# A change to a kernel

A Trainium2 kernel in raw Bass. Each change is traced through the code before it is run; then its result is given, and at the end why.

## The inputs

From the reference program:

~~~python
D_MODEL = 1024
BATCH = 1
SEQ = 256
DEPTH = 2
SC_GROUPS = 8
SC_WIDTH = 512
SC_WIDTH_CONV = 3
CF_GROUPS = 8
CF_WIDTH = 512
CF_WIDTH_CONV = 31
EV_IN = 3 * SC_WIDTH + 2 * CF_WIDTH
EV_OUT_IN = SC_WIDTH + CF_WIDTH
LRU_HEADS = 8
LRU_WIDTH = 512
LRU_BLOCK = LRU_WIDTH // LRU_HEADS
LRU_CONV = 4
LRU_C = 8.0
DIL_PATTERNS = ((128, 1), (512, 4), (2048, 16))
N_DIL_GROUPS = len(DIL_PATTERNS)
DIL_HEADS = 4
DIL_HEAD_DIM = 64
DIL_OUT = DIL_HEADS * DIL_HEAD_DIM
DIL_QKV = N_DIL_GROUPS * DIL_OUT
ATTN_BLOCK = 128
OD_IN = 2 * LRU_WIDTH + 3 * DIL_QKV
OD_OUT_IN = LRU_WIDTH + DIL_OUT
D_FF = 2816
FFN_CONV = 3
N_EVEN = (DEPTH + 1) // 2
N_ODD = DEPTH // 2
EPS = 1e-6
MIX_WIDTH = D_MODEL
POOL_WIDTH = MIX_WIDTH // 2
POOL_WINDOWS = (2, 4, 8, 16)
POOL_GROUPS = len(POOL_WINDOWS)
POOL_GC = POOL_WIDTH // POOL_GROUPS
N_HEADS = 4
QK_NOPE = 128
QK_ROPE = 64
V_HEAD = 128
QK_HEAD = QK_NOPE + QK_ROPE
MLA_WIDTH = N_HEADS * V_HEAD
Q_LORA = 384
KV_LORA = 256
Q_BLOCK = 128
def setup_inputs(seed=0):
    out = dict(first_inputs(seed))
    for name, value in second_inputs(seed + 1).items():
        if name != "x":
            out[name + "_2"] = value
    return out
def setup_inputs(seed=0):
    import zlib
    import numpy as np
    out = dict(_drawn_inputs(seed))
    spreads = {}
    factors = {'ev_cf_conv_b': 4.728,
     'ev_cf_ln_b': 8.0,
     'od_lru_conv_b': 3.863,
     'od_lru_ba': 32.679,
     'od_lru_bx': 8.0,
     'od_q_norm_g': 8.0,
     'od_k_norm_g': 8.0,
     'ffn_conv_b': 8.0,
     'ada_b_2': 6.86,
     'ffn1_norm_2': 8.0,
     'mix_norm_2': 6.043,
     'pool_scale_2': 6.293,
     'q_a_norm_2': 8.0,
     'kv_a_norm_2': 8.0,
     'ffn2_norm_2': 8.0}
    for name, (base, spread) in spreads.items():
        noise = np.random.default_rng([zlib.crc32(name.encode()), seed]).standard_normal(out[name].shape)
        drawn = base * np.exp(spread * noise) if base else spread * noise
        out[name] = __import__('jax').numpy.asarray(drawn.astype(out[name].dtype))
    for name, factor in factors.items():
        out[name] = (out[name] * factor).astype(out[name].dtype)
    return out
~~~

## The kernel

This version passes the check below. Parts that the changes do not touch are left out, as marked.

~~~python
from contextlib import ExitStack
import concourse.bass as bass
from concourse import mybir
F32 = mybir.dt.float32
F32R = mybir.dt.float32r
BF16 = mybir.dt.bfloat16
I32 = mybir.dt.int32
ALU = mybir.AluOpType
ACT = mybir.ActivationFunctionType
AX = mybir.AxisListType
P = 128
D = 1024
S = 256
KD = D // P
F = 2816
FB = 256
# ... lines 17 to 26 stand in the diff
LRU = 512
QKV = 768
QH, HN, HR, HV = 4, 128, 64, 128
def param_rows():
    r = []
    for l in range(2):
        r.append((f"mixn{l}", "mix_norm_g", (l,), 8))
        r.append((f"ffnn{l}", "ffn_norm_g", (l,), 8))
    r.append(("scw", "ev_sc_conv_w", (0,), 12))
    r.append(("cfb", "ev_cf_conv_b", (0,), 4))
    r.append(("lng", "ev_cf_ln_g", (0,), 4))
    r.append(("lnb", "ev_cf_ln_b", (0,), 4))
    r.append(("lcw", "od_lru_conv_w", (0,), 16))
    r.append(("lcb", "od_lru_conv_b", (0,), 4))
    r.append(("lba", "od_lru_ba", (0,), 4))
    r.append(("lbx", "od_lru_bx", (0,), 4))
    r.append(("lam", "od_lru_lam", (0,), 4))
    r.append(("c", "c_2", (), 8))
# ... lines 45 to 61 left out
def place_params():
    cols, groups, used = {}, [[]], 0
    order = sorted(param_rows(), key=lambda e: -e[3])
# ... lines 65 to 77 left out
def const_layout():
    at = 0
# ... lines 80 to 144 left out
FFNS = ["ffn0", "ffn1", "fa0", "fb0", "fa1", "fb1"]
UNIT_SIZE = {}
for _l in range(2):
    UNIT_SIZE[U0[f"w_in{_l}"] + 2] = KD * 192
    UNIT_SIZE[U0[f"q_b{_l}"]] = UNIT_SIZE[U0[f"q_b{_l}"] + 1] = 3 * 384
# ... lines 150 to 154 left out
FILL, _n = {}, 0
for _name, _k in ([("mix0", 4), ("y_ev", 4), ("ffn0", 4), ("mix1", 4), ("y_od", 3), ("ffn1", 4)]
                  + [(f"{_s}{_l}", _k) for _l in range(2) for _s, _k in
                     (("fa", 4), ("w", 4), ("cqn", 1), ("yw", 4), ("fb", 4))]):
# ... lines 159 to 179 stand in the diff
    parts, rest = [], TWO_PI
    for _ in range(3):
        e = math.floor(math.log2(rest)) - 7
        part = math.floor(rest / 2.0 ** e) * 2.0 ** e
        parts.append(part)
        rest -= part
    return parts + [rest]
def build(nc, A, const, out):
    ctx = ExitStack()
    with ctx:
# ... lines 190 to 193 left out
        raw = sb("raw", [P, RAW, UNIT])
        wh = sb("wh", [P, SPL, UNIT], F32R)
        wl = sb("wl", [P, SPL, UNIT], F32R)
        ada = sb("ada", [P, ADA_RING, KD, P])
# ... lines 198 to 202 left out
        WK = sb("WK", [P, 4608])
# ... lines 204 to 206 left out
        MOD = sb("MOD", [P, N_ADA])
# ... lines 208 to 210 left out
        CA = sb("CA", [P, KD])
# ... lines 212 to 220 left out
        def bank(i, a=0, n=512, rows=slice(0, P)):
            return PS[rows, i, a:a + n]
# ... lines 223 to 237 left out
        raw_in = [sem(f"raw_in{i}") for i in range(RAW)]
        hi_done = sem("hi_done")
        split_done = sem("split_done")
        w_used = sem("w_used")
        ada_in = [sem(f"ada_in{i}") for i in range(ADA_RING)]
        ada_used = sem("ada_used")
        ada_out = sem("ada_out")
# ... lines 245 to 250 left out
        hh_ready, h_ready = sem("hh_ready"), sem("h_ready")
# ... lines 252 to 267 left out
        def dilated_rounds():
            out = []
            for r, (b, heads) in enumerate(((0, (0, 1, 2, 3)), (1, (0, 1)), (1, (2, 3)))):
                nk = b + 1
                w = 3 * nk * P
                sc, va = [], []
                for i, h in enumerate(heads):
                    half = slice(64 * (h % 2), 64 * (h % 2) + 64)
                    chain = []
                    for g in range(3):
# ... lines 278 to 281 left out
                        for kb in range(nk):
                            v = Z[:, OD["V"] + kb * QKV + (4 * g + h) * 64:][:, 0:64]
                            chain.append((v, (i * w) // P + g * nk + kb))
                    va.append((PS[half, 7, (h // 2) * P:(h // 2 + 1) * P], chain))
                sc.sort(key=lambda e: (e[0] // w) % 2)
                m = mask[:, :, P:2 * P] if b == 0 else mask
                out.append({"b": b, "heads": heads, "w": w, "s": 0, "ns": 3, "pt": 3, "o": 7, "scores": sc,
                            "values": va, "S": (r % 2) * 1536, "PT": 3072, "scale": 1.0,
                            "masks": [(0, 3 * nk * P, m)]})
            return out
        def latent_rounds():
            out = []
            for b in range(NB):
                nk = b + 1
                w = nk * P
                sc, va = [], []
                for h in range(QH):
                    half = slice(64 * (h % 2), 64 * (h % 2) + 64)
                    sc.append((h * w, [
# ... lines 301 to 310 stand in the diff
        def parts_of(n):
            c = UNIT_SIZE.get(n, UNIT)
            src = raw[:, n % RAW, 0:c]
            if n - U0["q_b0"] not in (0, 1) and n - U0["q_b1"] not in (0, 1):
                return [(lambda w: w[:, n % SPL, 0:c], src)]
            src = src.rearrange("p (k h c) -> p k h c", k=3, h=2)
            def place(a, m):
                return lambda w: w[:, n % SPL, 0:c].rearrange("p (k n) -> p k n", k=3)[:, :, a:a + 2 * m].rearrange(
                    "p k (h c) -> p k h c", h=2)
            return [(place(0, HN), src[:, :, :, 0:HN]), (place(2 * HN, HR), src[:, :, :, HN:HN + HR])]
        block = ctx.enter_context(nc.Block())
        @block.sync
        def _(sp):
            sp.dma_start(Z[:, 0:2048].rearrange("p (b d) -> p b d", b=NB),
# ... lines 325 to 331 stand in the diff
                w = w.rearrange("(k p) n -> p k n", p=P)
                k = w.shape[1]
                for i, pair in enumerate(order):
                    c = min(256, width - 256 * pair)
                    load(n0 + i, w[:, :, 256 * pair:256 * pair + c], lambda s: s.rearrange("p (k n) -> p k n", k=k))
            def load_ffn(n0, gate, up, down):
                gate, up = (w.rearrange("(k p) n -> p k n", p=P) for w in (gate, up))
                down = down.rearrange("(j k p) n -> p j k n", k=2, p=P)
                def wide(n, w, j, off=0):
                    load(n, w[:, :, bass.ds(j * FB, FB)], lambda s: s.rearrange("p (k n) -> p k n", k=KD), off)
                def tall(n, j, off=0):
                    load(n, down[:, bass.ds(j, 1), :, :], lambda s: s.rearrange("p (j k n) -> p j k n", j=1, k=2), off)
                wide(n0, gate, 0)
                wide(n0 + 1, up, 0)
                with sp.Fori(0, 5) as i:
# ... lines 347 to 368 left out
            for b in range(NB):
                sp.wait_ge(ev("o_sb"), 2 * (b + 1))
                sp.dma_start(out[0].rearrange("(b p) d -> b p d", p=P)[b],
                             Z[:, b * D:(b + 1) * D]).then_inc(o_done, 16)
            sp.wait_ge(o_done, 16 * NB)
        @block.gpsimd
        def _(pool):
# ... lines 376 to 384 left out
            def unit(l, s, m, free):
                if free is not None:
                    pool.wait_ge(ada_used, free)
                pool.dma_start(ada[:, s], aw[:, l, :, bass.ds(m * P, P)]).then_inc(ada_in[s], 16)
            for s in range(ADA_RING):
                unit(0, s, s, None)
            for l in range(2):
                with pool.Fori(1 - l, 72 // ADA_RING) as i:
                    for s in range(ADA_RING):
                        unit(l, s, ADA_RING * i + s, ADA_RING * i + (72 * l + s - ADA_RING + 1))
            for l in range(2):
                pool.wait_ge(ev("lru_gates") if l == 0 else ev("pool_full"), 4 if l == 0 else 1)
                pool.dma_start(PW[:], A["pool_w_2"][l].rearrange("g c d -> c g d")).then_inc(aux_in[1 + l], 16)
        @block.tensor
# ... lines 399 to 445 stand in the diff
                                       lambda p, k: w(p, k, 0, 256), k_tiles)
# ... lines 447 to 467 stand in the diff
                    pe.wait_ge(fl_ready, j + (fb + 1))
                    for m in range(KD):
                        last = product(bank(m // 2, (m % 2) * S, S), lambda p, k: w(p, k, m * P, P),
                                       lambda p, k: F[p][:, par, k, :], 2, first=False)
                        if ends and m in (1, 3, 5):
                            last.then_inc(acc, 1)
# ... lines 474 to 483 stand in the diff
                        wide(n0 + 2 + 3 * b, 5 - b, i)
# ... lines 485 to 496 stand in the diff
                    rd = rounds[r]
                    if r and rd["s"] == rounds[r - 1]["s"]:
                        pe.wait_ge(ev(st + "_masked"), l * R + r)
                    flat = banks(rd["s"], rd["ns"])
                    for at, (dst, parts) in enumerate(rd["scores"]):
                        if at == len(rd["scores"]) // 2:
                            last.then_inc(ev(st + "_even"), 1)
                            pe.wait_ge(ev(st + "_even"), l * R + r + 1)
                        for i, (q, k) in enumerate(parts):
                            last = mm(flat[:, dst:dst + k.shape[1]], lhsT=q, rhs=k, start=i == 0,
                                      stop=i == len(parts) - 1)
                    last.then_inc(ev(st + "_scores"), 1)
                def turn(r):
                    rd = rounds[r]
                    pe.wait_ge(ev(st + "_probs"), l * R + r + 1)
                    if r and rd["pt"] == rounds[r - 1]["pt"]:
                        pe.wait_ge(ev(st + "_turned"), l * R + r)
                    flat = banks(rd["pt"], rd["ns"])
# ... lines 515 to 518 left out
                def values(r):
                    rd = rounds[r]
                    pe.wait_ge(ev(st + "_turned"), l * R + r + 1)
                    if r and rd["o"] == rounds[r - 1]["o"]:
                        pe.wait_ge(ev(st + "_taken"), l * R + r)
                    for dst, chain in rd["values"]:
                        for i, (v, c) in enumerate(chain):
                            last = mm(dst, lhsT=v, rhs=WK[:, rd["PT"] + c * P:rd["PT"] + (c + 1) * P],
                                      start=i == 0, stop=i == len(chain) - 1)
                    last.then_inc(ev(st + "_o"), 1)
                return scores, turn, values
# ... lines 530 to 543 left out
            norm("mix0")
            for u in range(10):
# ... lines 546 to 552 stand in the diff
            last.then_inc(ev("ln_sum"), 1)
            pe.wait_ge(ev("ln_sq"), 1)
# ... lines 555 to 560 stand in the diff
            ffn(0, "ffn0")
            norm("mix1")
            def qk_stat(i):
# ... lines 564 to 566 left out
                mm(bank(7), lhsT=cn("headones"), rhs=WK[:, (i % 2) * 512:(i % 2 + 1) * 512],
                   start=True, stop=True).then_inc(ev("qk_stat"), 1)
            for u in range(13):
                if u >= 4:
                    pe.wait_ge(z_out, 10 + u - 3)
                project(U0["od_in"] + u, u % 4, fill="mix1" if u == 0 else None, token=u >= 10)
                if u in (3, 4):
                    pe.wait_ge(aux_in[0], 16 * 16)
                    for t in (2 * u - 6, 2 * u - 5):
# ... lines 576 to 578 left out
                        mm(bank(4 + t % 2, 0, S), lhsT=PW[:, t, :], rhs=T[:, t, :], start=True, stop=True)
                        mm(bank(4 + t % 2, S, S), lhsT=PX[:, t, :], rhs=T[:, t, :], start=True,
# ... lines 581 to 583 left out
            rounds = dilated_rounds()
            scores, turn, values = attend("dil", 0, rounds)
# ... lines 586 to 594 stand in the diff
            values(1)
            turn(2)
            values(2)
            for u in range(4):
                project(U0["od_out"] + u, u, k_tiles=6, fill="y_od" if u == 0 else None)
            norm("ffn1")
            ffn(1, "ffn1")
            for l in range(2):
                norm(f"fa{l}")
                ffn(2 + 2 * l, f"fa{l}")
                norm(f"w{l}")
                n0 = U0[f"w_in{l}"]
                for u in range(5):
                    project(n0 + u, u, fill=f"w{l}" if u == 0 else None, narrow=64 if u == 2 else P)
                    if u == 3:
                        pe.wait_ge(ev("mq_sq"), 3 * l + 3)
                        for a, c, k in ((0, 0, 3), (3, S, 2)):
                            for t in range(k):
                                last = mm(bank(7, c, S), lhsT=cn("ones"), rhs=cols(WK, 0, 5)[:, a + t, :],
# ... lines 614 to 620 stand in the diff
                        pe.wait_ge(h_ready, FILL[f"cqn{l}"] + 1)
                    hq = lambda p, k: H[p][:, k, :]
                    for a in range(2):
                        product(bank(2 * i, a * S, S), lambda p, k: w(p, k, P * a, P), hq, 3)
                    last = product(bank(1, i * S, S), lambda p, k: w(p, k, 2 * P, P), hq, 3)
                    last.then_inc(w_used, 1)
                w = weights(U0[f"kv_b{l}"], 2)
                pe.wait_ge(ev("pool_in"), 2 * l + 2)
                for h in range(QH):
                    last = product(bank(3 + h // 2, (h % 2) * S, S), lambda p, k: w(p, k, 256 * h, P),
                                   lambda p, k: H[p][:, 3 + k, :], 2)
                last.then_inc(ev("kn_full"), 1)
                for b in range(NB):
                    last = product(bank(5 + 2 * b), lambda p, k: H[p][:, 3 + k, b * P:(b + 1) * P],
# ... lines 635 to 641 stand in the diff
                mm(bank(0, S, S), lhsT=cn("krrot", 64), rhs=Z[0:64, ML["KX"]:ML["KX"] + S], start=True,
                   stop=True).then_inc(ev("rot_full"), 1)
                pe.wait_ge(aux_in[1 + l], 16)
                pe.wait_ge(ev("pool_diff"), 4 * l + 4)
                for g in range(4):
                    last = mm(bank(1 + g // 2, (g % 2) * S, S), lhsT=PW[:, g, :],
# ... lines 648 to 650 left out
                scores, turn, values = attend("mla", l, rounds)
                pe.wait_ge(ev("rope"), l + 1)
                pe.wait_ge(ev("v_out"), 2 * l + 2)
                pe.wait_ge(ev("kn_out"), l + 1)
# ... lines 655 to 663 stand in the diff
                norm(f"fb{l}")
                ffn(3 + 2 * l, f"fb{l}")
# ... lines 666 to 674 left out
        def _(act):
            A_ = act.activation
            act.dma_start(CN[:], const).then_inc(const_in, 16)
            for name, src, index, rows in param_rows():
# ... lines 679 to 682 left out
                dst = WK[r:r + rows, g * P:(g + 1) * P]
                if name in ("qng", "kng"):
                    for h in range(2):
                        act.dma_start(dst[:, 64 * h:64 * h + 64], v.unsqueeze(0)).then_inc(par_in, 16)
# ... lines 687 to 689 left out
                act.dma_start(dst, v.rearrange("(t p) -> t p", p=P)).then_inc(par_in, 16)
            act.dma_start(RS[:, S:2 * S].bitcast(I32), A["positions_2"].to_broadcast([P, S])).then_inc(pos_in, 16)
# ... lines 692 to 700 stand in the diff
            def norm(name, shift=None, deferred=None):
                v = NORMS.index(name)
                for i in range(4):
                    act.wait_ge(x_ready, 4 * v + i + 1)
                    A_(cols(WK, 0, KD)[:, 2 * i:2 * i + 2, :], X[:, 2 * i:2 * i + 2, :], ACT.Square).then_inc(sq_ready, 1)
# ... lines 706 to 709 left out
                for c in range(4):
                    act.wait_ge(t_ready, 4 * v + c + 1)
                    if shift is None:
                        A_(HH[:, 2 * c:2 * c + 2, :], T[:, 2 * c:2 * c + 2, :], ACT.Copy).then_inc(hh_ready, 1)
                    else:
                        for t in (2 * c, 2 * c + 1):
                            last = A_(HH[:, t, :], T[:, t, :], ACT.Identity, bias=MOD[:, shift + t:shift + t + 1])
                        last.then_inc(hh_ready, 1)
                if deferred is not None:
                    hi(deferred)
            def fill(chunks, ready):
                for c in range(chunks):
                    ready(c)
                    A_(HH[:, 2 * c:2 * c + 2, :], T[:, 2 * c:2 * c + 2, :], ACT.Copy).then_inc(hh_ready, 1)
            def out_units(n0):
                for u in range(3):
                    hi(n0 + u + 3)
            def ffn(f):
                n0, fb, conv = U0[FFNS[f]], f * NFB, f < 2
# ... lines 729 to 735 stand in the diff
                        for m in range(2):
                            c = PCOL[f"fcw{f}"] + 2 * 22 + m
                            b = PCOL[f"fcb{f}"] + m
                            last = A_(C[:, m * S:(m + 1) * S], bank(gate, m * S, S), ACT.Identity,
                                      scale=PR[:, bass.ds(2 * j + c, 1)], bias=PR[:, bass.ds(2 * j + b, 1)])
# ... lines 741 to 743 left out
                    hi(ng + 3, off)
                    if conv:
                        act.wait_ge(g_tap, 4 * j + (4 * fb + 4))
                        A_(C, C, ACT.Silu).then_inc(g_act, 1)
                    hi(nu + 3, off)
# ... lines 749 to 751 left out
                    if nd is not None:
                        hi(nd + 3, off)
# ... lines 754 to 784 left out
            A_(CA[:], pc("c", 0, 8), ACT.Silu).then_inc(ev("silu_c"), 1)
# ... lines 786 to 788 left out
            for u in range(8):
                act.wait_ge(w_used, n0 + u + 1)
# ... lines 791 to 814 left out
            def ready(c):
                if c < 2:
                    act.wait_ge(ev("y_sc"), 2 * c + 2)
                else:
                    act.wait_ge(ev("y_cf"), 2 * c - 2)
# ... lines 820 to 837 left out
            for u in range(13):
                act.wait_ge(w_used, n0 + u + 1)
# ... lines 840 to 887 left out
            def ready(c):
                if c < 2:
                    act.wait_ge(ev("y_lru"), 2 * c + 2)
                else:
                    act.wait_ge(ev("dil_taken"), 3)
# ... lines 893 to 896 left out
            for l in range(2):
# ... lines 898 to 902 left out
                for u in range(5):
                    act.wait_ge(w_used, n0 + u + 1)
# ... lines 905 to 920 left out
                A_(HH[:, 0:5, :].rearrange("p t s -> p (t s)"), Z[:, 0:1280], ACT.Copy).then_inc(hh_ready, 1)
                nq = U0[f"q_b{l}"]
                act.wait_ge(w_used, nq + 1)
                A_(Z[:, ML["QN"]:ML["QN"] + 512], bank(0), ACT.Copy).then_inc(ev("q_out"), 1)
                hi(nq + 3)
                act.wait_ge(w_used, nq + 2)
# ... lines 927 to 929 left out
                act.wait_ge(w_used, nq + 3)
# ... lines 931 to 945 left out
                def ready(c):
                    if c < 2:
                        act.wait_ge(ev("y_pool"), 4 * l + 2 * c + 2)
                    else:
                        act.wait_ge(ev("mla_taken"), 2 * l + 2)
                fill(4, ready)
# ... lines 952 to 961 left out
        def _(dve):
            own = Steps(dve, dv)
            tt, ts, stt = dve.tensor_tensor, dve.tensor_scalar, dve.scalar_tensor_tensor
# ... lines 965 to 979 stand in the diff
                    dve.wait_ge(x_ready, 4 * v + t // 2 + 1)
                    own.mark(ts(T[:, t, :], X[:, t, :], gain(t), None, ALU.mult))
# ... lines 982 to 985 left out
                def chunk(c):
                    t = T[:, 2 * c:2 * c + 2, :]
                    tt(t, t, over(RS[:, 0:S], 2), ALU.mult).then_inc(t_ready, 1)
                def rest(c):
                    dve.wait_ge(hh_ready, FILL[name] + c + 1)
                    dve.wait_ge(t_ready, 4 * v + c + 1)
                    if shift is None:
                        tt(HL[:, 2 * c:2 * c + 2, :], T[:, 2 * c:2 * c + 2, :], HH[:, 2 * c:2 * c + 2, :].bitcast(F32),
                           ALU.subtract).then_inc(h_ready, 1)
                    else:
                        for t in (2 * c, 2 * c + 1):
                            last = stt(HL[:, t, :], T[:, t, :], MOD[:, shift + t:shift + t + 1],
                                       HH[:, t, :].bitcast(F32), ALU.add, ALU.subtract)
                        last.then_inc(h_ready, 1)
# ... lines 1000 to 1008 left out
                chunk(3)
                rest(2)
# ... lines 1011 to 1017 stand in the diff
                    ready(c)
                    dve.wait_ge(hh_ready, FILL[name] + c + 1)
                    tt(HL[:, 2 * c:2 * c + 2, :], T[:, 2 * c:2 * c + 2, :], HH[:, 2 * c:2 * c + 2, :].bitcast(F32),
                       ALU.subtract).then_inc(h_ready, 1)
            def residual(i, gate):
                if gate is None:
                    x = X[:, 2 * i:2 * i + 2, :]
                    tt(x, pairs(bank(i)), x, ALU.add).then_inc(x_ready, 1)
                    return
                for t in (2 * i, 2 * i + 1):
                    last = stt(X[:, t, :], bank(i, (t % 2) * S, S), gate(t), X[:, t, :], ALU.mult, ALU.add)
                last.then_inc(x_ready, 1)
            def out_units(n0, gate=None):
                for u in range(4):
                    dve.wait_ge(w_used, n0 + u + 1)
                    residual(u, gate)
                    if u < 3:
# ... lines 1035 to 1043 stand in the diff
                    if conv:
                        dve.wait_ge(g_first, j + (fb + 1))
                        for k in (1, 0):
                            d = 2 - k
                            for m in range(2):
                                w = PCOL[f"fcw{f}"] + k * 22 + m
                                if k == 0:
                                    dve.wait_ge(g_tap, 4 * j + (4 * fb + m + 1))
                                stt(C[:, m * S + d:(m + 1) * S], bank(4 + par, m * S, S - d),
                                    PR[:, bass.ds(2 * j + w, 1)], C[:, m * S + d:(m + 1) * S],
# ... lines 1054 to 1060 stand in the diff
                    tt(FL[:, par].rearrange("p t s -> p (t s)"), G, FH[:, par].rearrange("p t s -> p (t s)").bitcast(F32),
# ... lines 1062 to 1071 stand in the diff
                    for b in range(2):
                        part(2 * i + (1 + b), 1 - b, n0 + 2 + 3 * b, n0 + 3 + 3 * b, n0 + 4 + 3 * b, i)
                if last:
                    for b in range(2):
                        part(9 + b, 1 - b, n0 + 26 + 3 * b, n0 + 27 + 3 * b, n0 + 28 + 3 * b)
                for i in range(4):
                    if i < 3:
                        dve.wait_ge(acc, 3 * f + i + 1)
                    else:
                        dve.wait_ge(w_used, n0 + 33)
                    residual(i, gate)
            def attention(st, l, rounds):
                R = len(rounds)
                def masked(r):
                    rd = rounds[r]
                    n, w = len(rd["heads"]), rd["w"]
# ... lines 1088 to 1185 left out
            dve.wait_ge(w_used, n0 + 10)
            own.wait(padded)
            SP_ = cols(Z, EV["P"], 4, 2 + S)
            for i in range(2):
                tt(SP_[:, 2 * i:2 * i + 2, 2:], pairs(bank(2 + i)), pairs(Z[:, EV["C"] + 512 * i:][:, 0:512]),
# ... lines 1191 to 1194 left out
            for k in range(3):
                for t in range(4):
                    w = pc("scw", 4 * k + t)
                    if k == 0:
                        marks.append(own.mark(ts(C[:, t, :], SP_[:, t, 0:S], w, None, ALU.mult)))
                    else:
                        own.wait(marks[4 * (k - 1) + t])
                        marks.append(own.mark(stt(C[:, t, :], SP_[:, t, k:k + S], w, C[:, t, :], ALU.mult, ALU.add)))
# ... lines 1203 to 1209 stand in the diff
            def ready(c):
                if c < 2:
                    dve.wait_ge(ev("y_sc"), 2 * c + 2)
                else:
                    dve.wait_ge(ev("y_cf"), 2 * c - 2)
            dve.wait_ge(ev("ln_diff"), 1)
            dve.wait_ge(ev("ln_root"), 1)
# ... lines 1217 to 1222 stand in the diff
            norm("mix1", lambda t: pc("mixn1", t), deferred=U0["od_in"] + 2)
            n0 = U0["od_in"]
            XP = cols(Z, OD["X"], 4, 3 + S)
            own.mark(dve.memset(XP[:, :, 0:3], 0.0))
            for i, name in enumerate(("lba", "lbx")):
# ... lines 1228 to 1233 left out
            own.link(ts(z, e, 2.0, None, ALU.add))
            own.link(dve.reciprocal(z, z))
            own.link(tt(z, z, e, ALU.mult))
            own.link(tt(z2, z, z, ALU.mult))
            own.link(ts(p, z2, 1.0 / 15, 1.0 / 13, ALU.mult, ALU.add))
# ... lines 1239 to 1296 left out
            for t in range(4):
                tt(T[:, t, :], SQ[:, t * S:(t + 1) * S], cols(Z, OD["G"], 4)[:, t, :], ALU.mult).then_inc(ev("y_lru"), 1)
# ... lines 1299 to 1311 left out
            ada_read("att")
            def ready(c):
                if c < 2:
                    dve.wait_ge(ev("y_lru"), 2 * c + 2)
                else:
                    dve.wait_ge(ev("dil_taken"), 3)
            fill("y_od", 3, ready)
            out_units(U0["od_out"])
            norm("ffn1", lambda t: pc("ffnn1", t), deferred=U0["ffn1"] + 2)
# ... lines 1321 to 1327 stand in the diff
                for i in range(2):
                    own.mark(ts(HG[:, 2 * l + i, :], MOD[:, m0 + 16 + 48 * i:m0 + 24 + 48 * i], 0.5, None, ALU.mult))
# ... lines 1330 to 1332 left out
                norm(f"fa{l}", gain(0), shift=m0, deferred=U0[f"fa{l}"] + 2)
# ... lines 1334 to 1336 left out
                UP = cols(Z, ML["U"], 4, 16 + S)
                own.mark(dve.memset(UP[:, :, 0:16], 0.0))
                for u in range(4):
                    lo(n0 + u + 3)
# ... lines 1341 to 1347 left out
                dve.wait_ge(hh_ready, FILL[f"cqn{l}"] + 1)
                dve.wait_ge(ev("mq_normed"), 5 * l + 5)
                tt(HL[:, 0:5, :].rearrange("p t s -> p (t s)"), Z[:, 0:1280],
                   HH[:, 0:5, :].rearrange("p t s -> p (t s)").bitcast(F32), ALU.subtract).then_inc(h_ready, 1)
# ... lines 1352 to 1354 left out
                WA, WB = cols(WK, 0, 4, 16 + S), cols(WK, 1088, 4, 16 + S)
                src, dst, other = UP, WA, WB
                for g in range(4):
# ... lines 1358 to 1360 left out
                    src, dst, other = dst, other, dst
# ... lines 1362 to 1381 left out
                tt(KR, KR, WK[:, 512:768], ALU.add).then_inc(ev("rope"), 1)
                dve.wait_ge(ev("kn_full"), l + 1)
                dve.tensor_copy(Z[:, ML["KN"]:ML["KN"] + 1024], banks(3, 2)).then_inc(ev("kn_out"), 1)
                lo(n0 + 10)
# ... lines 1386 to 1390 left out
                masked, probs = attention("mla", l, rounds)
# ... lines 1392 to 1395 left out
                def ready(c):
                    if c < 2:
                        dve.wait_ge(ev("y_pool"), 4 * l + 2 * c + 2)
# ... lines 1399 to 1404 stand in the diff
            norm("final", lambda t: pc("fin", t))
INS = ["x", "mix_norm_g", "ffn_norm_g", "ev_w_in", "ev_sc_conv_w", "ev_cf_conv_w", "ev_cf_conv_b", "ev_cf_ln_g",
# ... lines 1407 to 1426 left out
~~~

## The check

Each version is built for the chip and then run in the instruction-level simulator with its race detector on. The run must end, and the outputs must be finite and agree with the reference within bounds. A version can fail by a data race, a semaphore race, a deadlock, NaN or inf, wrong values, a read of memory that it has not written, or a refusal by the build. The simulator fills memory that was never written with NaN and refuses most reads of bytes that still belong to an earlier tile.

## Change 1, to the kernel above

~~~diff
--- before.py
+++ after.py
@@ -17,10 +17,10 @@
 NFB = F // FB
 EPS = 1e-6
 NB = S // P
-RAW = 6
+RAW = 3
 SPL = 3
 UNIT = 2048
-ADA_RING = 2
+ADA_RING = 8
 N_ADA = 144
 SC = CF = 512
 TAPS = 31
@@ -159,21 +159,14 @@
     FILL[_name] = _n
     _n += _k
 NORMS = ["mix0", "ffn0", "mix1", "ffn1", "fa0", "w0", "fb0", "fa1", "w1", "fb1", "final"]
-ADA_GAP = {"conv": 18, "ffn0": 6, "mix1": 6, "att": 22, "ffn1": 6, "fa0": 6, "w0": 8, "mla": 6}
-ADA_FFN = ("ffn0f", "ffn1f", "fa0f")
-def ada_plan():
-    plan, a, b = {}, 0, 0
-    for what in ("conv", "ffn0", "ffn0f", "mix1", "att", "ffn1", "ffn1f", "fa0", "fa0f", "w0", "mla"):
-        plan[what] = (a, b)
-        a, b = (a + 2 * NFB, b + NFB) if what in ADA_FFN else (a + ADA_GAP[what], b + 1)
-    return plan, a
-ADA, _a = ada_plan()
+ADA_GAP = {"mix0": (18, 0), "conv": (24, 8), "ffn0": (3, 4), "mix1": (3, 4), "att": (22, 12), "ffn1": (3, 4),
+           "fa0": (3, 4), "w0": (3, 4), "mla": (6, 0), "yw0": (12, 0), "fb0": (3, 4), "fa1": (0, 0)}
+ADA, _a = {}, 0
+for _name, _k in ADA_GAP.items():
+    ADA[_name] = _a
+    _a += sum(_k)
 assert _a == N_ADA
 N_PAR = len(param_rows()) + 2
-GM_AFTER = [0, 0]
-for _l in range(2):
-    GM_AFTER[_l] = min(b + (1 if w in ADA_GAP else NFB) for w, (a, b) in ADA.items()
-                       if a + (ADA_GAP.get(w) or 2 * NFB) >= 72 * (_l + 1))
 TWO_PI = 6.283185307179586
 def two_pi_parts():
     import math
@@ -301,10 +294,10 @@
                         (Z[:, ML["QN"] + h * S + b * P:][:, 0:P], Z[:, ML["KN"] + h * S:][:, 0:w]),
                         (Z[half, ML["QR"] + (h // 2) * S + b * P:ML["QR"] + (h // 2) * S + (b + 1) * P],
                          Z[half, ML["KR"]:ML["KR"] + w])]))
-                    va.append((bank(7 - b, h * P, P),
+                    va.append((bank((7, 0)[b], h * P, P),
                                [(Z[:, ML["V"] + kb * 512 + h * P:][:, 0:P], h * nk + kb) for kb in range(nk)]))
                 sc.sort(key=lambda e: (e[0] // w) % 2)
-                out.append({"b": b, "heads": tuple(range(QH)), "w": w, "s": b, "ns": nk, "pt": 3 + b, "o": 7 - b,
+                out.append({"b": b, "heads": tuple(range(QH)), "w": w, "s": b, "ns": nk, "pt": 3 + b, "o": (7, 0)[b],
                             "scores": sc, "values": va, "S": (0, 512)[b], "PT": (3072, 3584)[b],
                             "scale": (HN + HR) ** -0.5})
             return out
@@ -325,7 +318,7 @@
                          A["x"][0].rearrange("(b p) d -> p b d", p=P)).then_inc(x_in, 16)
             def load(n, src, view, off=0):
                 if n >= RAW:
-                    sp.wait_ge(split_done, n - RAW + 1 + RAW * off)
+                    sp.wait_ge(split_done, n - RAW + 1 + 6 * off)
                 slot = raw[:, n % RAW, 0:UNIT_SIZE.get(n, UNIT)]
                 sp.dma_start(view(slot), src).then_inc(raw_in[n % RAW], 16)
             def load_in(n0, w, order, width):
@@ -399,47 +392,45 @@
         def _(pe):
             mm = pe.matmul
             H, F = (HH, HL), (FH, FL)
-            def product(dst, lhs, rhs, k_tiles, first=True, ready=None):
-                for k in range(k_tiles):
-                    if ready is not None:
-                        ready(k)
-                    for i, (a, b) in enumerate(((0, 0), (0, 1), (1, 0), (1, 1))):
-                        last = mm(dst, lhsT=lhs(a, k), rhs=rhs(b, k), start=first and k == 0 and i == 0,
-                                  stop=first and k == k_tiles - 1 and i == 3, skip_group_check=not first)
+            def product(dst, lhs, rhs, k_tiles, first=True, fill=None):
+                order = [(k, a, b) for k in range(k_tiles) for a, b in ((0, 0), (0, 1), (1, 0))]
+                if fill:
+                    order = [(k, a, 0) for k in range(k_tiles) for a in (0, 1)] + [(k, 0, 1) for k in range(k_tiles)]
+                for i, (k, a, b) in enumerate(order):
+                    if fill and k % 2 == 0 and a == 0:
+                        pe.wait_ge((hh_ready, h_ready)[b], FILL[fill] + k // 2 + 1)
+                    last = mm(dst, lhsT=lhs(a, k), rhs=rhs(b, k), start=first and i == 0,
+                              stop=first and i == len(order) - 1, skip_group_check=not first)
                 return last
             def weights(n, k_tiles, off=0):
-                pe.wait_ge(split_done, n + 1 + RAW * off)
+                pe.wait_ge(split_done, n + 1 + 6 * off)
                 v = [w[:, n % SPL, 0:UNIT_SIZE.get(n, UNIT)].rearrange("p (k n) -> p k n", k=k_tiles)
                      for w in (wh, wl)]
                 return lambda part, k, a, m: v[part][:, k, a:a + m]
-            def chunks_of(fill):
-                return lambda k: pe.wait_ge(h_ready, FILL[fill] + k // 2 + 1) if k % 2 == 0 else None
-            def ada_units(a, n, col, bk, off=0):
-                for i in range(n):
-                    s = (a + i) % ADA_RING
-                    pe.wait_ge(ada_in[s], 16 * ((a + i) // ADA_RING + 1) + 16 * (4 // ADA_RING) * off)
+            def ada_units(name, part):
+                at, n = ADA[name] + (ADA_GAP[name][0] if part else 0), ADA_GAP[name][part]
+                if not part and at:
+                    pe.wait_ge(ada_out, at)
+                for a in range(at, at + n):
+                    pe.wait_ge(ada_in[a % ADA_RING], 16 * (a // ADA_RING + 1))
                     for k in range(KD):
-                        last = mm(bank(bk, col + i, 1), lhsT=ada[:, s, k, :], rhs=CA[:, k:k + 1],
+                        last = mm(bank(6, a - ADA[name], 1), lhsT=ada[:, a % ADA_RING, k, :], rhs=CA[:, k:k + 1],
                                   start=k == 0, stop=k == KD - 1)
                     last.then_inc(ada_used, 1)
-            def ada_batch(what):
-                a, b = ADA[what]
-                if b:
-                    pe.wait_ge(ada_out, b)
-                ada_units(a, ADA_GAP[what], 0, 6)
             def norm(name):
                 v = NORMS.index(name)
                 if name in ADA_GAP:
-                    ada_batch(name)
+                    ada_units(name, 0)
                 for t in range(KD):
                     if t % 2 == 0:
                         pe.wait_ge(sq_ready, 4 * v + t // 2 + 1)
                     last = mm(bank(7, 0, S), lhsT=cn("ones"), rhs=cols(WK, 0, KD)[:, t, :],
                               start=t == 0, stop=t == KD - 1)
                 last.then_inc(stat, 1)
+                if name in ADA_GAP:
+                    ada_units(name, 1)
             def project(n, bk, k_tiles=KD, fill=None, token=False, narrow=P):
                 w = weights(n, k_tiles)
-                ready = chunks_of(fill) if fill else None
                 for m in range(2):
                     if token:
                         last = product(bank(bk, m * S, S), lambda p, k: H[p][:, k, m * P:(m + 1) * P],
@@ -447,21 +438,17 @@
                     else:
                         c = narrow if m else P
                         last = product(bank(bk, m * S, S, slice(0, c)), lambda p, k: w(p, k, m * P, c),
-                                       lambda p, k: H[p][:, k, :], k_tiles, ready=None if m else ready)
+                                       lambda p, k: H[p][:, k, :], k_tiles, fill=None if m else fill)
                 last.then_inc(w_used, 1)
             def ffn(f, name):
                 n0, fb = U0[FFNS[f]], f * NFB
-                place = FFNS[f] + "f"
-                with_ada = place in ADA_FFN
-                a0, b0 = ADA[place] if with_ada else (0, 0)
                 for i in range(4):
                     mm(pairs(bank(i), P), lhsT=ZB[:], rhs=over(ZB[:], 4), start=True, stop=False, skip_group_check=True)
                 def wide(n, bk, off=0, fill=None):
                     w = weights(n, KD, off)
                     for m in range(2):
                         last = product(bank(bk, m * S, S), lambda p, k: w(p, k, m * P, P),
-                                       lambda p, k: H[p][:, k, :], KD,
-                                       ready=chunks_of(fill) if fill and m == 0 else None)
+                                       lambda p, k: H[p][:, k, :], KD, fill=None if m else fill)
                     last.then_inc(w_used, 1)
                 def down(n, par, j, off=0, ends=False):
                     w = weights(n, 2, off)
@@ -474,10 +461,8 @@
                     last.then_inc(w_used, 1)
                 wide(n0, 4, fill=name)
                 if name in ADA_GAP:
-                    pe.wait_ge(ada_out, ADA[name][1] + 1)
+                    pe.wait_ge(ada_out, ADA[name] + sum(ADA_GAP[name]))
                 wide(n0 + 1, 6)
-                if with_ada:
-                    ada_units(a0, 2, 0, 7)
                 with pe.Fori(0, 5) as i:
                     for b in range(2):
                         pe.wait_ge(f_ready, 2 * i + (fb + b + 1))
@@ -485,12 +470,7 @@
                         pe.wait_ge(f_ready, 2 * i + (fb + b + 2))
                         wide(n0 + 3 + 3 * b, 6, i)
                         down(n0 + 4 + 3 * b, b, 2 * i + b, i)
-                        if with_ada:
-                            pe.wait_ge(ada_out, 2 * i + (b0 + 1 + b))
-                            ada_units(a0 + 2 + 2 * b, 2, 0, 7, i)
                 down(n0 + 32, 0, NFB - 1, ends=True)
-                if with_ada:
-                    pe.wait_ge(ada_out, b0 + NFB)
             def attend(st, l, rounds):
                 R = len(rounds)
                 def scores(r):
@@ -546,7 +526,7 @@
                 if u >= 6:
                     pe.wait_ge(z_out, u - 5)
                 project(U0["ev_in"] + u, u % 6, fill="mix0" if u == 0 else None)
-            ada_batch("conv")
+            ada_units("conv", 0)
             pe.wait_ge(ev("cf_conv"), 4)
             for t in range(4):
                 last = mm(bank(7, 0, S), lhsT=cn("ones"), rhs=cols(Z, 1144, 4)[:, t, :], start=t == 0, stop=t == 3)
@@ -555,6 +535,7 @@
             for t in range(4):
                 last = mm(bank(7, 0, S), lhsT=cn("ones"), rhs=cols(WK, 0, 4)[:, t, :], start=t == 0, stop=t == 3)
             last.then_inc(ev("ln_var"), 1)
+            ada_units("conv", 1)
             for u in range(4):
                 project(U0["ev_out"] + u, u, fill="y_ev" if u == 0 else None)
             norm("ffn0")
@@ -586,9 +567,10 @@
             pe.wait_ge(ev("qk_n"), 6)
             pe.wait_ge(z_out, 23)
             scores(0)
-            ada_batch("att")
+            ada_units("att", 0)
             scores(1)
             turn(0)
+            ada_units("att", 1)
             scores(2)
             values(0)
             turn(1)
@@ -614,7 +596,7 @@
                                           start=t == 0, stop=t == k - 1)
                         last.then_inc(ev("mq_stat"), 1)
                 if l == 0:
-                    ada_batch("mla")
+                    ada_units("mla", 0)
                 for i in range(2):
                     w = weights(U0[f"q_b{l}"] + i, 3)
                     if i == 0:
@@ -635,7 +617,7 @@
                                    lambda p, k: w(p, k, 0, 1024).rearrange("p (h c) -> p h c", c=256)[:, :, 128:256], 2)
                 last.then_inc(w_used, 1)
                 if l == 0:
-                    pe.wait_ge(ada_out, ADA["mla"][1] + 1)
+                    pe.wait_ge(ada_out, ADA["mla"] + sum(ADA_GAP["mla"]))
                 pe.wait_ge(ev("q_out"), 3 * l + 3)
                 mm(bank(6), lhsT=cn("rot"), rhs=Z[:, ML["QR"]:ML["QR"] + 512], start=True, stop=True)
                 mm(bank(0, 0, S), lhsT=cn("krdup", 64), rhs=Z[0:64, ML["KX"]:ML["KX"] + S], start=True, stop=True)
@@ -655,9 +637,11 @@
                 scores(0)
                 pe.wait_ge(ev("y_pool"), 4 * l + 4)
                 scores(1)
+                if l == 0:
+                    ada_units("yw0", 0)
                 turn(0)
+                values(0)
                 turn(1)
-                values(0)
                 values(1)
                 for u in range(4):
                     project(U0[f"w_out{l}"] + u, u, fill=f"yw{l}" if u == 0 else None)
@@ -692,9 +676,9 @@
             def hi(n, off=0):
                 if n >= NUNITS:
                     return
-                act.wait_ge(raw_in[n % RAW], 16 * (n // RAW + 1) + 16 * off)
+                act.wait_ge(raw_in[n % RAW], 16 * (n // RAW + 1) + 16 * (6 // RAW) * off)
                 if n >= SPL:
-                    act.wait_ge(w_used, n - SPL + 1 + RAW * off)
+                    act.wait_ge(w_used, n - SPL + 1 + 6 * off)
                 for dst, src in parts_of(n):
                     last = A_(dst(wh), src, ACT.Copy)
                 last.then_inc(hi_done, 1)
@@ -729,7 +713,7 @@
                 def part(j, par, ng, nu, nd, off=0):
                     C = WK[:, par * 512:(par + 1) * 512]
                     gate = 4 + par
-                    act.wait_ge(w_used, ng + 1 + RAW * off)
+                    act.wait_ge(w_used, ng + 1 + 6 * off)
                     if not (isinstance(j, int) and j == 0):
                         act.wait_ge(f_ready, j + fb)
                     if conv:
@@ -965,15 +949,14 @@
             def lo(n, off=0):
                 if n >= NUNITS:
                     return
-                dve.wait_ge(hi_done, n + 1 + RAW * off)
+                dve.wait_ge(hi_done, n + 1 + 6 * off)
                 for dst, src in parts_of(n):
                     last = tt(dst(wl), src, dst(wh).bitcast(F32), ALU.subtract)
                 last.then_inc(split_done, 1)
-            def ada_read(what, bk=6):
-                a, b = ADA[what]
-                n = ADA_GAP[what]
-                dve.wait_ge(ada_used, a + n)
-                tt(MOD[:, a:a + n], bank(bk, 0, n), MOD[:, a:a + n], ALU.add).then_inc(ada_out, 1)
+            def ada_read(name):
+                at, n = ADA[name], sum(ADA_GAP[name])
+                dve.wait_ge(ada_used, at + n)
+                tt(MOD[:, at:at + n], bank(6, 0, n), MOD[:, at:at + n], ALU.add).then_inc(ada_out, n)
             def norm(name, gain, shift=None, deferred=None, then=None):
                 v = NORMS.index(name)
                 for t in range(KD):
@@ -1011,7 +994,7 @@
                 rest(3)
                 if deferred is not None:
                     lo(deferred)
-                if name in ADA_GAP:
+                if sum(ADA_GAP.get(name, ())):
                     ada_read(name)
             def fill(name, chunks, ready):
                 for c in range(chunks):
@@ -1035,9 +1018,6 @@
                         lo(n0 + u + 3)
             def ffn(f, gate=None):
                 n0, fb, conv = U0[FFNS[f]], f * NFB, f < 2
-                place = FFNS[f] + "f"
-                with_ada = place in ADA_FFN
-                a0, b0 = ADA[place] if with_ada else (0, 0)
                 def part(j, par, ng, nu, nd, off=0):
                     C = WK[:, par * 512:(par + 1) * 512]
                     G = WK[:, 1024 + par * 512:1024 + (par + 1) * 512]
@@ -1054,7 +1034,7 @@
                                     ALU.mult, ALU.add).then_inc(g_tap, 1)
                     lo(ng + 3, off)
                     dve.wait_ge(g_act, j + (fb + 1))
-                    dve.wait_ge(w_used, nu + 1 + RAW * off)
+                    dve.wait_ge(w_used, nu + 1 + 6 * off)
                     tt(G, bank(6), C, ALU.mult).then_inc(f_ready, 1)
                     lo(nu + 3, off)
                     dve.wait_ge(fh_ready, j + (fb + 1))
@@ -1062,10 +1042,6 @@
                        ALU.subtract).then_inc(fl_ready, 1)
                     if nd is not None:
                         lo(nd + 3, off)
-                    if with_ada:
-                        dve.wait_ge(ada_used, 2 * j + (a0 + 2))
-                        m = MOD[:, bass.ds(2 * j + a0, 2)]
-                        tt(m, bank(7, 0, 2), m, ALU.add).then_inc(ada_out, 1)
                 part(0, 0, n0, n0 + 1, None)
                 last = f == len(FFNS) - 1
                 with dve.Fori(0, 4 if last else 5) as i:
@@ -1203,7 +1179,6 @@
             for t in range(4):
                 own.wait(marks[-4 + t])
                 tt(T[:, t, :], C[:, t, :], cols(Z, EV["B"], 4)[:, t, :], ALU.mult).then_inc(ev("y_sc"), 1)
-            ada_read("conv")
             dve.wait_ge(ev("ln_sum"), 1)
             Dv = cols(Z, EV["A"], 4)
             stt(Dv, over(bank(7, 0, S), 4), -1.0 / CF, V, ALU.mult, ALU.add).then_inc(ev("ln_diff"), 1)
@@ -1217,6 +1192,7 @@
             own.link(dve.reciprocal(RS[:, 0:S], RT[:, 0:S]))
             tt(Dv, Dv, over(RS[:, 0:S], 4), ALU.mult).then_inc(ev("ln_normed"), 1)
             fill("y_ev", 4, ready)
+            ada_read("conv")
             out_units(U0["ev_out"])
             norm("ffn0", lambda t: pc("ffnn0", t), deferred=U0["ffn0"] + 2)
             ffn(0)
@@ -1321,7 +1297,7 @@
             ffn(1)
             for l in range(2):
                 m0 = 72 * l
-                dve.wait_ge(ada_out, GM_AFTER[l])
+                dve.wait_ge(ada_out, min(N_ADA, ADA[f"fa{l}"]))
                 for i in range(3):
                     own.mark(stt(GM[:, 3 * l + i, :], MOD[:, m0 + 24 * i + 8:m0 + 24 * i + 16], 1.0,
                                  pc(f"n{i + 1}{l}", 0, KD), ALU.add, ALU.mult))
@@ -1399,6 +1375,8 @@
                     else:
                         dve.wait_ge(ev("mla_taken"), 2 * l + 2)
                 fill(f"yw{l}", 4, ready)
+                if l == 0:
+                    ada_read("yw0")
                 out_units(U0[f"w_out{l}"], lambda t: MOD[:, m0 + 40 + t:m0 + 41 + t])
                 norm(f"fb{l}", gain(2), shift=m0 + 48, deferred=U0[f"fb{l}"] + 2)
                 ffn(3 + 2 * l, half(1))
~~~

### Trace

1. Hunks in order:
 - `RAW` 6→3, `ADA_RING` 2→8: buffers `raw`, `ada`, semaphores `raw_in`, `ada_in`.
 - `ADA_GAP` becomes pairs, and `ADA` becomes a running start column; `ADA_FFN` and `GM_AFTER` go.
 - Latent rounds: output bank of b=1 moves from 6 to 0.
 - `load`: factor `RAW` becomes 6.
 - PE `product`: three terms, with a new fill order on `hh_ready`/`h_ready`; `ada_units(name, part)` on bank 6; `norm` issues both parts.
 - PE `ffn`: ada work on bank 7 removed; wait becomes a unit count.
 - PE conv, att, mla and yw0 placements; `turn`/`values` reordered.
 - ACT `hi` and `part`, DVE `lo` and `part`: factor 6.
 - DVE `ada_read`: increments by n; calls moved for conv and added for yw0; the `MOD` wait changes.
 - The gpsimd block has no hunk, but depends on `ADA_RING`.

2. Space. `raw` shrinks by 3·2048·4 = 24576 bytes per partition. `ada` grows by 6·8·128·4 = 24576. The total is unchanged.

3. Raw ring with 3 slots. `sp.wait_ge(split_done, n - RAW + 1 + 6 * off)`: unit 3 waits for 1, unit 4 for 2. Inside the FFN loop six units pass per trip, so off=1 adds 6 to the count. In `hi`, `16 * (6 // RAW) * off` adds 32 per trip, which is two loads per slot. Since 6 % 3 = 0, slot `n % RAW` is constant over trips. Each load waits for the split of the slot's previous unit, so one `raw_in` never has two loads in flight. The weight ring keeps `w_used >= n-2+6*off`. This closes.

4. Three-term product. The dropped term is low times low. The high part is the F32R copy and the low part is the remainder, so the lost term is second order in the rounding. Can the new fill order read early? For k even and a=0, high passes wait `hh_ready >= FILL+k//2+1`, and low passes wait the same count on `h_ready`. HH chunk c is written by ACT before that `hh_ready` increment, and HL by DVE before `h_ready`. For `y_od`, k=0..5 asks for three chunks, matching `fill("y_od", 3, ready)`. Closed.

5. Ada table by hand: mix0 0 (18), conv 18 (32), ffn0 50 (7), mix1 57 (7), att 64 (34), ffn1 98 (7), fa0 105 (7), w0 112 (7), mla 119 (6), yw0 125 (12), fb0 137 (7), fa1 144 (0). The sum is 144, so the assert holds. `ada_out` is now a column count. The DVE waits for 105 before layer 0, reached by the ffn1 read; for layer 1 it waits for 144, reached by fb0. fa1 has n=0 on PE and is skipped on DVE.

6. Does bank 6 get overwritten before its read? conv part 0 waits for `ada_out >= 18`, ffn0 for 50, and `wide(n0 + 1, 6)` waits for 57. att waits for 64, and the dilated rounds use banks 0–5 and 7. The last FFN up product in bank 6 is read before `f_ready`, and the last `down` waits for `fl_ready` after it. These close. Whether start-up transposes use bank 6 before mix0's new writes sits in omitted lines and is left there.

7. Loader for `ada`, ring 8. Eight units start free. Then l=0, i=1, s=0 loads unit 8 with free = 8 + (0+0-8+1) = 1. Mid: l=1, i=0, s=0 loads unit 72 with free = 65. Last: l=1, i=8, s=7 loads unit 143 with free = 64 + 72 = 136. In general unit n waits for `ada_used >= n-7`. PE waits `16 * (a // 8 + 1)`, which matches the slot count. The ring itself is consistent.

8. What stands behind that loader on the same queue? After both `Fori` loops come `pool.wait_ge(ev("lru_gates") ...)` and `pool.dma_start(PW[:], A["pool_w_2"][l]...).then_inc(aux_in[1 + l], 16)`. These are in a separate `for l in range(2)`, after all 144 loads. So the layer 0 `PW` load is reached only once the wait for `ada_used >= 136` has passed.

9. Who consumes `aux_in[1]`, and how many ada units has PE done by then? In latent layer 0 the PE order is: norms fa0 and w0, `ada_units("mla", 0)`, q_b and kv_b products, the wait `ada_out >= 125`, the rope products, and then `pe.wait_ge(aux_in[1 + l], 16)` with l=0. Units finished there are mix0 through mla, 119 + 6 = 125, so `ada_used` is 125. The next units are `ada_units("yw0", 0)`, placed after `scores(0)` and `scores(1)`, and so after this wait.

10. Does gpsimd get through on 125? Unit 132 needs 125 and passes. Unit 133 (l=1, i=7, s=5) has free = 56 + (72+5-7) = 126 and blocks. The PW load stands behind it. The wait needs one more ada unit from PE, while PE needs `aux_in[1]` from that PW load.

11. Can another increment open either wait? `ada_used` is raised only by `last.then_inc(ada_used, 1)` in `ada_units`, which is PE code past the blocked wait. The only printed increment of `aux_in[1]` is the PW load; the other printed use is `aux_in[0]` for the LRU weights. The old table ended with mla, with every unit up to 144 consumed before this point, so the loader was empty by then. Moving 12 units to yw0 and 7 to fb0 leaves 19 behind the wait, against a ring of 8. The cycle holds on every schedule.

12. Remaining places. In the latent rounds, output b=1 goes to bank 0, which held scores of round 0. `values(1)` waits for `_turned` of round 1, and `turn` waits for `_probs`, by when the bank 0 scores have been taken. yw0 in bank 6 follows the rope use; its reads lie in omitted lines. All of this comes after the blocked point.

13. Weighing: no printed line gives an earlier certain fault. Bank 6 at mix0 is only an open point in hidden lines. The certain event is that PE waits for `aux_in[1]`, gpsimd waits for `ada_used >= 126`, and the other engines then starve. The forecast is a deadlock in the first latent layer.

Verdict before the run: it deadlocks (chance of passing: 4 in 100).

### Result

The version deadlocked.

~~~text
DeadlockException: Deadlock detected!
simulate(): machine quiescent with 30 timeline(s) still parked — deadlock:
  core 0 I-10743: parked on SemWait { wait: SyncWait { sync_type: semaphore, id: 145, ant_name: Some("ev_pool_full"), wait_mode: sem_ge_imm, wait_value: Some(1), wait_reg: None }, receive_overhead_ns: 7 }
  core 0 I-11393: parked on SemWait { wait: SyncWait { sync_type: semaphore, id: 108, ant_name: Some("split_done"), wait_mode: sem_ge_reg, wait_value: None, wait_reg: Some("SP_tmp_338") }, receive_overhead_ns: 0 }
  core 0 I-11422: parked on SemWait { wait: SyncWait { sync_type: semaphore, id: 118, ant_name: Some("ada_used"), wait_mode: sem_ge_reg, wait_value: None, wait_reg: Some("Pool_tmp_735") }, receive_overhead_ns: 8 }
[cut]
~~~

## Trying a fix

Steps 8 to 11 found it: Pool_tmp_735 on ada_used is the loader at unit 133, wanting 126 of 125. The ev_pool_full wait for 1 is likely a layer 0 reader behind the tensor engine's aux_in[1]; split_done with SP_tmp_338 is the starved weight loader.

~~~diff
--- before.py
+++ after.py
@@ -386,5 +386,4 @@
                     for s in range(ADA_RING):
                         unit(l, s, ADA_RING * i + s, ADA_RING * i + (72 * l + s - ADA_RING + 1))
-            for l in range(2):
                 pool.wait_ge(ev("lru_gates") if l == 0 else ev("pool_full"), 4 if l == 0 else 1)
                 pool.dma_start(PW[:], A["pool_w_2"][l].rearrange("g c d -> c g d")).then_inc(aux_in[1 + l], 16)
~~~

The layer 0 PW load now follows unit 71, which needs only ada_used 64, reached in mix1. lru_gates likely comes from projections 3 and 4, before att needs unit 72, so no new cycle forms. Layer 1's load still follows unit 143. The main risk is a hidden second fault: projection 0 writes bank 0 after fill chunk 0 alone, while round 1's latent output may still await its copy; that is safe only if the copy precedes the fill. Chance of passing: 77 in 100.

The patched version passed the check.

The run confirms that the cycle is gone and that no second fault showed; the patched version was not run on a chip. The patch cures the fault with one line. Unit 72 needs `ada_used` 65, which only `att` brings, so no prefetch is lost if `lru_gates` comes from projections 3 and 4, as the try guessed from left-out lines. The bank 0 risk stayed quiet; its copy is not printed.

## Why change 1 failed

The deciding rule is that a queue stuck at a wait issues nothing behind it. It is not written in the code; it fits the message, and the repair bears it out, since it only moves a `PW` load within its queue. A chip would hang too: the Trainium skill's page on debugging hangs lists unsatisfiable semaphore waits as a cause.

The trace in hindsight. The forecast was right, and steps 8 to 11 decided it. The recounts agree: unit 143 needs 136, 12 + 7 = 19 units lie behind the wait, and the table sums to 144.

Steps 6 and 12 left open bank 6 at start-up and the reads of the rope product in bank 6 that `yw0` overwrites, both in left-out lines. Step 12 also did not ask whether projection 0 of `w_out` could write bank 0 before the round 1 output there is taken. The patched version changes only the gpsimd loader, so its pass settles these doubts for the simulator.

To carry over. When work fed by a ring of loads moves later on its consumer, find every instruction queued behind those loads on the issuing engine, and check that the consumer does not wait for one of them, directly or through another engine, before freeing enough ring slots.
